# A change to a kernel

A Trainium2 kernel in Tile for eight cores. Each change is traced through the code before it is run; then its result is given, and at the end why.

## The inputs

From the reference program:

~~~python
D_MODEL = 2048
BATCH = 1
SEQ = 256
DEPTH = 2
RMS_EPS = 1e-6
GLA_WIDTH = D_MODEL // 2
GLA_HEADS = 4
GLA_KEY_WIDTH = GLA_WIDTH // 2
GLA_DK = GLA_KEY_WIDTH // GLA_HEADS
GLA_DV = GLA_WIDTH // GLA_HEADS
GLA_GATE_RANK = 16
GLA_GATE_TAU = 16.0
GLA_CHUNK = 64
GLA_SPLITS = (GLA_KEY_WIDTH, GLA_KEY_WIDTH, GLA_WIDTH, GLA_WIDTH, GLA_GATE_RANK)
GLA_COLS = sum(GLA_SPLITS)
RWKV_WIDTH = D_MODEL - GLA_WIDTH
RWKV_HEAD = 64
RWKV_HEADS = RWKV_WIDTH // RWKV_HEAD
RWKV_DECAY_LORA = max(32, int(round(1.8 * RWKV_WIDTH ** 0.5 / 32)) * 32)
RWKV_AAA_LORA = max(32, int(round(1.8 * RWKV_WIDTH ** 0.5 / 32)) * 32)
RWKV_GATE_LORA = max(32, int(round(0.6 * RWKV_WIDTH ** 0.8 / 32)) * 32)
RWKV_SPLITS = (RWKV_WIDTH, RWKV_WIDTH, RWKV_WIDTH, RWKV_DECAY_LORA, RWKV_AAA_LORA, RWKV_GATE_LORA)
RWKV_COLS = sum(RWKV_SPLITS)
RWKV_LN_EPS = RWKV_HEAD * 1e-5
MIX_IN_COLS = GLA_COLS + RWKV_COLS
MOBA_HEADS = 16
MOBA_HD = D_MODEL // MOBA_HEADS
MOBA_BLOCK = 256
~~~

The reference program's inputs, by name, type and shape, before any split over the cores:

~~~text
x: bfloat16 [1, 256, 2048]
norm_mix: bfloat16 [2, 2048]
norm_ffn: bfloat16 [2, 2048]
norm_final: bfloat16 [2048]
mix_in_w: bfloat16 [1, 2048, 6448]
gla_gate_w2: bfloat16 [1, 16, 512]
gla_gate_b: bfloat16 [1, 512]
gla_norm: bfloat16 [1, 256]
rwkv_mu: bfloat16 [1, 3360]
rwkv_w0: bfloat16 [1, 1024]
rwkv_w2: bfloat16 [1, 64, 1024]
rwkv_a0: bfloat16 [1, 1024]
rwkv_a2: bfloat16 [1, 64, 1024]
rwkv_g2: bfloat16 [1, 160, 1024]
rwkv_k_k: bfloat16 [1, 1024]
rwkv_k_a: bfloat16 [1, 1024]
rwkv_r_k: bfloat16 [1, 16, 64]
rwkv_ln_w: bfloat16 [1, 1024]
rwkv_ln_b: bfloat16 [1, 1024]
mix_out_w: bfloat16 [1, 2048, 2048]
attn_qkv_w: bfloat16 [1, 2048, 6144]
attn_out_w: bfloat16 [1, 2048, 2048]
ffn_gate_w: bfloat16 [2, 2048, 5632]
ffn_up_w: bfloat16 [2, 2048, 5632]
ffn_down_w: bfloat16 [2, 5632, 2048]
~~~

## The kernel

This version passes the check below. Parts that the changes do not touch are left out, as marked.

~~~python
import math
import numpy as np
from concourse import mybir
import concourse.bass as bass
AX = ("core_a", "core_b", "hbm")
BF = mybir.dt.bfloat16
F32 = mybir.dt.float32
U16 = mybir.dt.uint16
I32 = mybir.dt.int32
ACT = mybir.ActivationFunctionType
OP = mybir.AluOpType
XY = mybir.AxisListType
PE = mybir.EngineType.PE
G8 = [list(range(8))]
KAPPA = -0.6065306597126334
K2 = 0.5 * KAPPA
SYNC = mybir.DependencyInfo(mybir.DependencyClass.Sync, mybir.DependencyReason.DATA)
NOSYNC = mybir.DependencyInfo(mybir.DependencyClass.NoSync, mybir.DependencyReason.DATA)
def input_shard_spec():
    col = (None, None, AX)
    return {
        "mix_in_w": col, "mix_out_w": col, "attn_out_w": col,
        "ffn_gate_w": col, "ffn_up_w": col, "ffn_down_w": (None, AX, None),
        "norm_ffn": (None, AX), "norm_final": (AX,),
        "rwkv_w0": (None, AX), "rwkv_a0": (None, AX), "rwkv_k_k": (None, AX), "rwkv_k_a": (None, AX),
        "rwkv_ln_w": (None, AX), "rwkv_ln_b": (None, AX), "rwkv_r_k": (None, AX, None),
        "rwkv_w2": col, "rwkv_a2": col, "rwkv_g2": col,
        "gla_gate_w2": (None, None, ("core_a", "core_b")), "gla_gate_b": (None, ("core_a", "core_b")),
        "gla_norm": (None, "hbm"),
    }
EARLY = ("dl", "twa", "sqk", "th", "km", "rn", "kn", "am", "E2", "fk", "sg")
MERGE = ("n2", "d20", "d21", "d30", "d31", "dl00", "dl01", "dl10", "dl11", "X00", "X01", "X10", "X11")
def const_tables():
# ... lines 34 to 38 left out
    def blk(b):
        return (i[:, None] // b == i[None, :] // b).astype(np.float32)
    lev = []
    for b in (8, 16, 32, 64):
# ... lines 43 to 49 left out
    D = (s - (t + 128)).astype(np.float32)
    M = np.where(D <= 0, 0.0, -1e30).astype(np.float32)
# ... lines 52 to 58 left out
def kernel(tc, ins, outs):
# ... lines 60 to 67 left out
    V, S, T, GP = nc.vector, nc.scalar, nc.tensor, nc.gpsimd
    dma = nc.sync.dma_start
    NCB = cb_np.shape[1]
    with tc.sbuf_pool(name="wp", bufs=1) as wp, tc.sbuf_pool(name="sb", bufs=1) as sb, \
            tc.sbuf_pool(name="mx0", bufs=1) as mx0, tc.sbuf_pool(name="mx1", bufs=1) as mx1, \
            tc.psum_pool(name="ps", bufs=1) as psp:
        half = [0]
        bump = {}
        def ov(h, region, shape, dt, name):
            n = int(np.prod(shape[1:])) * (4 if dt == F32 else 2)
            o = bump.get((h, region), 6688 if region == "m" else 0)
            bump[(h, region)] = o + (n + 31) // 32 * 32
            return (mx0, mx1)[h].tile(shape, dt, name=name, offset=o)
        later_tiles = {}
        def lt(h, shape, dt, name):
            if (h, name) not in later_tiles:
                later_tiles[(h, name)] = ov(h, "l", shape, dt, f"{name}_l{h}")
            return later_tiles[(h, name)]
        def pt(name, bank):
            return psp.tile([128, 512], F32, name=name, tag=f"{bank}_{half[0]}")
        def ptb(name, bank):
            return psp.tile([128, 8, 128], BF, name=name, tag=f"{bank}_{half[0]}")
        def mm(out, lhsT, rhs, start=True, stop=True):
            return T.matmul(out, lhsT, rhs, start=start, stop=stop)
        def rsqrt_mean(y, ss, n, eps, nm):
            t = sb.tile([128, 2], F32, name="nt_" + nm)
            V.tensor_scalar(t[:, 0:1], ss, 0.5 / n, 0.5 * eps, OP.mult, OP.add)
            V.tensor_scalar(y.bitcast(I32), t[:, 0:1].bitcast(I32), -0.5, 1597463007.0 - 2.0 ** 22, OP.mult, OP.add)
            for _ in range(2):
                V.scalar_tensor_tensor(t[:, 1:2], y, t[:, 0:1], y, OP.mult, OP.mult)
                V.scalar_tensor_tensor(y, t[:, 1:2], 1.5, y, OP.subtract, OP.mult)
        g2 = nc.gpsimd.dma_start
        idt = sb.tile([128, 128], BF, name="idt")
        pr0 = sb.tile([16, 128], BF, name="pr0")
        x_sb = [sb.tile([128, 2048], BF, name=f"x_sb{h}", tag=f"t1{h}") for h in range(2)]
        wm = wp.tile([128, 16, 806], BF, name="wm", tag="w_a")
        def ld_wm(c):
            dma(out=wm[:, 2 * c:2 * c + 2, :], in_=ins["mix_in_w"][0, c * 256:(c + 1) * 256, :].rearrange("(k p) c -> p k c", p=128))
        dma(out=x_sb[0][:], in_=ins["x"][0, 0:128, :])
# ... lines 107 to 111 left out
        pr = sb.tile([18, 128], BF, name="pr")
# ... lines 113 to 121 left out
        for c in range(2, 8):
            if c == 6:
                dma(out=x_sb[1][:], in_=ins["x"][0, 128:256, :])
            ld_wm(c)
        ident = idt[:]
        cb = sb.tile([128, NCB], BF, name="cb")
        dma(out=cb[:], in_=cb_d[:, :])
        lw2 = sb.tile([128, 5, 128], BF, name="lw2")
        V.memset(lw2[:], 0.0)
# ... lines 131 to 135 left out
        fb = sb.tile([128, 640], BF, name="fb")
# ... lines 137 to 140 left out
        def wdma(out, in_):
            i = dma(out=out, in_=in_)
            if len(flight) >= 3:
                tc.add_manual_dep(i.ins, flight[-3].ins.name, SYNC, reason="throttle")
            elif flight_gate:
                tc.add_manual_dep(i.ins, flight_gate[0].ins.name, SYNC, reason="gate")
            flight.append(i)
        flight_gate = []
        wmo = wp.tile([128, 16, 256], BF, name="wmo", tag="w_o")
        wg, wu, wd = [None, None], [None, None], [None, None]
        def load_mo():
            for c in range(4):
                wdma(wmo[:, 4 * c:4 * c + 4, :], ins["mix_out_w"][0, c * 512:(c + 1) * 512, :].rearrange("(k p) c -> p k c", p=128))
        def load_ffn(l):
            wg[l] = [wp.tile([128, 2, 704], BF, name=f"wg{l}{c}", tag=f"w_g{c}") for c in range(8)]
            wu[l] = [wp.tile([128, 2, 704], BF, name=f"wu{l}{c}", tag=f"w_u{c}") for c in range(8)]
            for c in range(8):
                wdma(wg[l][c][:], ins["ffn_gate_w"][l, c * 256:(c + 1) * 256, :].rearrange("(k p) c -> p k c", p=128))
                wdma(wu[l][c][:], ins["ffn_up_w"][l, c * 256:(c + 1) * 256, :].rearrange("(k p) c -> p k c", p=128))
            wd[l] = wp.tile([128, 6, 2048], BF, name=f"wd{l}", tag="w_a")
            for k in range(5):
                wdma(wd[l][:, k, :], ins["ffn_down_w"][l, k * 128:(k + 1) * 128, :])
            wdma(wd[l][0:64, 5, :], ins["ffn_down_w"][l, 640:704, :])
        half[0] = 0
        S.preload_act_table_set("exp_and_others")
        p0 = ptb("p0", "b")
        T.transpose(p0[:, 0, 0:16], pr0[:, :], ident[0:16, 0:16])
        pb0 = sb.tile([128, 16], BF, name="pb0")
        V.tensor_copy(pb0[:], p0[:, 0, 0:16])
        hres = [sb.tile([128, 2, 128], F32, name=f"hres{h}") for h in range(2)]
        Pgb = wp.tile([128, 2, 8, 806], BF, name="Pgb", tag="w_p")
        Pg = [Pgb[:, h, :, :] for h in range(2)]
        xgb = sb.tile([128, 2, 16, 128], BF, name="xgb", tag="t2")
        xgs, pps, sss = {}, {}, {}
        def x_tr(h, c):
            half[0] = h
            p = ptb(f"xt{h}{c}", f"c{c}")
            for k in range(8):
                T.transpose(p[:, k, :], x_sb[h][:, (8 * c + k) * 128:(8 * c + k + 1) * 128], ident)
            V.tensor_tensor(xgb[:, h, 8 * c:8 * c + 8, :], p[:], pb0[:, 8 * c:8 * c + 8].unsqueeze(2).to_broadcast([128, 8, 128]), OP.mult)
        def x_ss(h):
            ss = sss[h] = sb.tile([128, 2], F32, name=f"ssx{h}")
            sq = (mx0, mx1)[h].tile([128, 2048], BF, name=f"sqx{h}", offset=2048)
            S.activation(sq[:], x_sb[h][:], ACT.Square, accum_out=ss[:, 0:1])
            rsqrt_mean(ss[:, 1:2], ss[:, 0:1], 2048, 1e-6, f"x{h}")
            half[0] = h
            pps[h] = [pt(f"pp{h}{j}", "bg"[j]) for j in range(2)]
        def proj_k(h, k):
            for j in range(2):
                mm(pps[h][j][:, 0:403], xgb[:, h, k, :], wm[:, k, j * 403:(j + 1) * 403], k == 0, k == 15)
        def proj_send(h):
            ss, pp = sss[h], pps[h]
            po = (mx0, mx1)[h].tile([128, 806], BF, name=f"po{h}", offset=6144)
            S.activation(po[:, 0:403], pp[0][:, 0:403], ACT.Copy, scale=ss[:, 1:2])
            i = V.tensor_scalar(po[:, 403:806], pp[1][:, 0:403], ss[:, 1:2], None, OP.mult)
            if h == 0:
                flight_gate.append(i)
            with tc.collective(replica_groups=G8, shared_outs=[Pg[h]], sems=1, stream=f"s{h}") as cc:
                i = cc.remote_dma_broadcast_einops(Pg[h], po[:], remote_sem=cc.sems[0], repeat="R p f -> S p R f")
                cc.wait_inc(cc.sems[0], i, acquire=[Pg[h]])
        def own_x(h):
            half[0] = h
            p = ptb(f"xr{h}", "g")
            for c in range(2):
                T.transpose(p[:, c, :], x_sb[h][:, bass.ds(pid * 256 + c * 128, 128)], ident)
            S.copy(hres[h][:], p[:, 0:2, :])
        x_ss(0)
        x_ss(1)
        with tc.manual_schedule(engines={PE}):
            x_tr(0, 0)
            x_tr(0, 1)
# ... lines 212 to 222 left out
            for k in range(6, 14):
                proj_k(1, k)
            half[0] = 0
            psw = ptb("psw", "c0")
            T.transpose(psw[:, 0, 0:18], pr[:, :], ident[0:18, 0:18])
            for k in range(14, 16):
                proj_k(1, k)
            proj_send(1)
        load_mo()
        load_ffn(0)
        half[0] = 0
        pf = sb.tile([128, 28], F32, name="pf")
        V.tensor_copy(pf[:, 0:18], psw[:, 0, 0:18])
        V.tensor_scalar(pf[:, 18:20], pf[:, 11:13], 0.5, None, OP.mult)
        V.tensor_scalar(pf[:, 20:21], pf[:, 14:15], 0.5, None, OP.mult)
        V.tensor_scalar(pf[:, 21:22], pf[:, 14:15], -0.5, 1.0, OP.mult, OP.add)
        V.memset(pf[:, 22:23], 10.0 * math.log(2.0))
        V.memset(pf[:, 23:24], -K2)
        V.memset(pf[:, 24:25], K2)
        V.memset(pf[:, 25:26], -0.5)
        V.memset(pf[:, 26:27], 0.5)
        V.memset(pf[:, 27:28], 64e-5)
        gc16 = sb.tile([128, 2], F32, name="gc16")
        V.memset(gc16[:, 0:1], -1.0 / 16)
        V.memset(gc16[:, 1:2], 1.0 / 16)
        rkb = sb.tile([128, 2], BF, name="rkb")
        V.tensor_scalar(rkb[:], cb[:, C_HM:C_HM + 2], pf[:, 15:16], None, OP.mult)
        ones_t = sb.tile([128, 128], F32, name="ones_t")
        V.memset(ones_t[:], 1.0)
# ... lines 252 to 254 left out
        minc = cb[:, C_M4 + 128:C_M4 + 256].bitcast(U16)
        one_b = cb[:, C_ONE:C_ONE + 1]
        stA = {}
        trw = [sb.tile([128, 6, 132], BF, name=f"trw{h}") for h in range(2)]
        V.memset(trw[0][:, :, 0:1], 0.0)
        attm_ = [sb.tile([128, 128], BF, name=f"attm{h}") for h in range(2)]
        sc4_ = [[sb.tile([128, 4, 128], BF, name=f"sc4{h}{j}") for j in range(2)] for h in range(2)]
        nd1_ = [sb.tile([128, 2, 128], BF, name=f"nd1{h}") for h in range(2)]
        CS_ = [sb.tile([128, 129], F32, name=f"CS{h}") for h in range(2)]
# ... lines 264 to 269 left out
        lns, tanhs, pins, later = {}, {}, {}, []
        def mixer(h, oT):
            half[0] = h
            P = Pg[h].rearrange("p r f -> p (r f)")
            attm, sc4, nd1, CS = attm_[h], sc4_[h], nd1_[h], CS_[h]
            def w(shape, dt, nm):
                reg = "e" if nm in EARLY else "t" if nm in MERGE else "m"
                return ov(h, reg, shape, dt, f"{nm}_{h}")
            def after(pin, i):
                if h == 1:
                    tc.add_manual_dep(i.ins, pins[pin].ins.name, NOSYNC, reason="order")
            def tanh(out, in_, **kw):
                i = S.activation(out, in_, ACT.Tanh, **kw)
                if h == 1:
                    for l in lns[0]:
                        tc.add_manual_dep(i.ins, l.ins.name, NOSYNC, reason="act table")
                tanhs.setdefault(h, []).append(i)
            def ln(out, in_, **kw):
                i = S.activation(out, in_, ACT.Ln, **kw)
                tc.add_manual_dep(i.ins, lnset.ins.name, NOSYNC, reason="act table")
                lns.setdefault(h, []).append(i)
# ... lines 291 to 293 left out
            if h == 1:
                tc.add_manual_dep(i.ins, pins["sc0"].ins.name, NOSYNC, reason="order")
# ... lines 296 to 311 left out
            def shift(j):
                V.scalar_tensor_tensor(lr[:, j, :], dl[:, j, :], pf[:, 5 + j:6 + j], tr[:, j, 1:129], OP.mult, OP.add)
# ... lines 314 to 358 left out
            for t_ in tanhs[h]:
                tc.add_manual_dep(lnset.ins, t_.ins.name, NOSYNC, reason="act table")
# ... lines 361 to 409 left out
            def evac(j, dst, src):
                if h == 0 and j == 1:
                    V.tensor_copy(dst, src)
                else:
                    S.copy(dst, src)
# ... lines 415 to 421 left out
            def grow(name, j, d, parts, extra=None):
                p = pt(name, f"c{j}")
                v = p[:, 0:384].rearrange("p (a t) -> p a t", a=3)
                with tc.manual_schedule(engines={PE}):
                    mm(v[:, 0:2, :], ident, d, True, False)
                    for a_ in range(2):
                        mm(v[:, a_, :], parts[a_][0], parts[a_][1], False, a_ == 1)
                    if extra:
                        mm(v[:, 2, :], extra[0], extra[1])
                return v
# ... lines 432 to 478 left out
            BB = w([128, 128], F32, "BB")
            LG = w([128, 128], F32, "LG")
# ... lines 481 to 485 left out
            for l in range(4):
                for j in range(2):
# ... lines 488 to 490 left out
                    if h == 1 and l == 0:
                        tc.add_manual_dep(i.ins, pins["op0"].ins.name, NOSYNC, reason="order")
                    if h == 1 and l == 1:
                        later.append(i)
                    X = w([128, 128], BF, f"X{l % 2}{j}")
# ... lines 496 to 513 left out
            U = w([128, 128], BF, "U")
# ... lines 515 to 544 left out
            tc.add_manual_dep(i.ins, lnset.ins.name, NOSYNC, reason="act table")
# ... lines 546 to 549 left out
            if h == 0:
# ... lines 551 to 554 left out
                srw = sb.tile([128, 128], F32, name="srw")
# ... lines 556 to 595 left out
            if h == 0:
# ... lines 597 to 604 left out
                sgl = sb.tile([128, 256], F32, name="sgl")
# ... lines 606 to 608 left out
            for c in range(2):
                i = T.transpose(pot[:, c, :], oc[:, c, :], ident)
                tc.add_manual_dep(i.ins, lasty.ins.name, NOSYNC, reason="order")
            pins[f"oT{h}"] = S.copy(oT[:], pot[:, 0:2, :])
        bias = sb.tile([128, 2, 256], F32, name="bias")
        def make_bias():
            cf = lt(0, [128, 512], F32, "cf")
            slo = sb.tile([128, 2], F32, name="slo")
            g2(out=cf[:], in_=cf_d[:, 0:512])
            g2(out=slo[:], in_=sl_d[bass.ds(pid, 1), :].to_broadcast([128, 2]))
            g2(out=fb[:, 384:640], in_=ins["norm_final"][:].unsqueeze(0).to_broadcast([128, 256]))
            for j in range(2):
                i = V.scalar_tensor_tensor(bias[:, j, :], cf[:, 0:256], slo[:, j:j + 1], cf[:, 256:512], OP.mult, OP.add)
                tc.add_manual_dep(i.ins, pins["ff00"].ins.name, NOSYNC, reason="order")
        def gather(h, dst, src):
            with tc.collective(replica_groups=G8, shared_outs=[dst], sems=1, stream=f"s{h}") as cc:
                i = cc.remote_dma_broadcast_einops(dst, src, remote_sem=cc.sems[0], repeat="R p f -> S p R f")
                cc.wait_inc(cc.sems[0], i, acquire=[dst])
        def a2a(h, dst, src):
            with tc.collective(replica_groups=G8, shared_outs=[dst], sems=1, stream=f"s{h}") as cc:
                i = cc.remote_dma_broadcast_einops(dst, src, remote_sem=cc.sems[0], rearrange="R p S f -> S p R f")
                cc.wait_inc(cc.sems[0], i, acquire=[dst])
        oTt = [sb.tile([128, 2, 128], BF, name=f"oT{h}") for h in range(2)]
        oAllb = sb.tile([128, 2, 8, 256], BF, name="oAllb", tag="t2")
        oAll = [oAllb[:, h, :, :] for h in range(2)]
        pay = [sb.tile([128, 258], BF, name=f"pay{h}") for h in range(2)]
        hAll = [lt(h, [128, 8, 258], BF, "hAll") for h in range(2)]
        zrt = [sb.tile([128, 8, 256], BF, name=f"zr{h}", tag=f"t1{h}") for h in range(2)]
        zt_ = [lt(h, [128, 8, 256], BF, "zt") for h in range(2)]
        zt = [zt_[h][:] for h in range(2)]
        zr = [zrt[h][:] for h in range(2)]
        def hi_lo(h, ss):
            V.tensor_copy(pay[h][:, 256:257], ss)
            V.tensor_tensor(pay[h][:, 257:258], ss, pay[h][:, 256:257], OP.subtract)
        def send_h(h, gcol):
            half[0] = h
            sqh = lt(h, [128, 256], BF, "sqh")
            for c in range(2):
                V.tensor_scalar(pay[h][:, c * 128:(c + 1) * 128], hres[h][:, c, :], pf[:, gcol[c]:gcol[c] + 1], None, OP.mult)
            for c in range(2):
                S.activation(sqh[:, c * 128:(c + 1) * 128], hres[h][:, c, :], ACT.Square)
            pss = pt(f"pss{h}", "b")
            with tc.manual_schedule(engines={PE}):
                for c in range(2):
                    mm(pss[:, 0:1], sqh[:, c * 128:(c + 1) * 128], one_b, c == 0, c == 1)
            hi_lo(h, pss[:, 0:1])
            gather(h, hAll[h][:], pay[h][:])
        def out_proj(h, wo, mixer_order):
            half[0] = h
            gather(h, oAll[h], oTt[h][:].rearrange("p c t -> p (c t)"))
            for c in range(2):
                p = pt(f"pop{h}{c}", f"c{c}")
                n = 0
                with tc.manual_schedule(engines={PE}):
                    for R in range(8):
                        for cc_ in range(2):
                            kt_ = cc_ * 8 + R if mixer_order else 2 * R + cc_
                            pins[f"op{h}"] = mm(p[:, 0:128], wo[:, kt_, c * 128:(c + 1) * 128], oAll[h][:, R, cc_ * 128:(cc_ + 1) * 128], n == 0, n == 15)
                            n += 1
                V.tensor_tensor(hres[h][:, c, :], p[:, 0:128], hres[h][:, c, :], OP.add)
        def rstd(h):
            half[0] = h
            r = sb.tile([128, 4], F32, name=f"r{h}")
            V.reduce_sum(r[:, 0:1], hAll[h][:, :, 256:258], axis=XY.XY)
            rsqrt_mean(r[:, 1:2], r[:, 0:1], 2048, 1e-6, f"r{h}")
            return r
        def ffn(h, l):
            half[0] = h
            r = rstd(h)
            V.tensor_scalar(r[:, 2:3], r[:, 1:2], 0.5, None, OP.mult)
            V.tensor_tensor(r[:, 3:4], r[:, 2:3], r[:, 1:2], OP.mult)
            act = lt(h, [128, 704], BF, "act")
            sgt = lt(h, [128, 704], F32, "sgt")
            for j in range(2):
                pgt = pt(f"pgt{h}", ("c0", "b")[j])
                pup = pt(f"pup{h}", ("c1", "g")[j])
                js = slice(j * 352, (j + 1) * 352)
                with tc.manual_schedule(engines={PE}):
                    for k in range(16):
                        xT = hAll[h][:, k // 2, (k % 2) * 128:(k % 2) * 128 + 128]
                        i = mm(pgt[:, 0:352], xT, wg[l][k // 2][:, k % 2, js], k == 0, k == 15)
                        pins.setdefault(f"ff{h}{l}", i)
                        if h == 1 and j == 1 and k == 0:
                            tc.add_manual_dep(i.ins, pins[f"ph0{l}"].ins.name, NOSYNC, reason="order")
                        mm(pup[:, 0:352], xT, wu[l][k // 2][:, k % 2, js], k == 0, k == 15)
                S.activation(sgt[:, js], pgt[:, 0:352], ACT.Tanh, scale=r[:, 2:3])
                V.scalar_tensor_tensor(sgt[:, js], sgt[:, js], 1.0, pgt[:, 0:352], OP.add, OP.mult)
                V.scalar_tensor_tensor(act[:, js], pup[:, 0:352], r[:, 3:4], sgt[:, js], OP.mult, OP.mult)
            pat_ = ptb(f"pact{h}", "c0")
            aT = lt(h, [128, 6, 128], BF, "aT")
            for k in range(6):
                n = 128 if k < 5 else 64
                T.transpose(pat_[0:n, k, :], act[:, k * 128:k * 128 + n], ident)
            S.copy(aT[:, 0:5, :], pat_[:, 0:5, :])
            V.tensor_copy(aT[0:64, 5, :], pat_[0:64, 5, :])
            zv = zt[h].rearrange("p s f -> p (s f)")
            for q in range(4):
                p = pt(f"pdn{h}{q}", ("c1", "b", "g", "c1")[q])
                with tc.manual_schedule(engines={PE}):
                    for k in range(6):
                        n = 128 if k < 5 else 64
                        i = mm(p[:], aT[0:n, k, :], wd[l][0:n, k, q * 512:(q + 1) * 512], k == 0, k == 5)
                        if h == 0 and l == 0 and q == 0 and k == 0:
                            tc.add_manual_dep(i.ins, pins["op1"].ins.name, NOSYNC, reason="order")
                if q % 2 == 0:
                    S.copy(zv[:, q * 512:(q + 1) * 512], p[:])
                else:
                    V.tensor_copy(zv[:, q * 512:(q + 1) * 512], p[:])
            a2a(h, zr[h], zt[h])
            ph = pt(f"ph{h}", "c0")
            with tc.manual_schedule(engines={PE}):
                if l == 0:
                    for c in range(2):
                        for R in range(8):
                            pins[f"ph{h}{l}"] = mm(ph[:, c * 128:(c + 1) * 128], zr[h][:, R, c * 128:(c + 1) * 128], ident, R == 0, R == 7)
                else:
                    for R in range(8):
                        pins[f"ph{h}{l}"] = mm(ph[:, 0:256], ident, zr[h][:, R, :], R == 0, R == 7)
            return ph
        kT = sb.tile([128, 2, 256], BF, name="kT")
        vT = [sb.tile([128, 256], BF, name=f"vT{h}") for h in range(2)]
        def attn(h):
            half[0] = h
            r = rstd(h)
            pqk, pvv = pt(f"pqk{h}", "c0"), pt(f"pvv{h}", "c1")
            with tc.manual_schedule(engines={PE}):
                for k in range(16):
                    xT = hAll[h][:, k // 2, (k % 2) * 128:(k % 2) * 128 + 128]
                    i = mm(pqk[:], xT, wqkv[:, k, 0:2, :].rearrange("p a c -> p (a c)"), k == 0, k == 15)
                    if h == 0 and k == 14:
                        tc.add_manual_dep(i.ins, pins["ph10"].ins.name, NOSYNC, reason="order")
                    mm(pvv[:, 0:256], xT, wqkv[:, k, 2, :], k == 0, k == 15)
            qk = lt(h, [128, 512], BF, "qk")
            V.tensor_scalar(qk[:], pqk[:], r[:, 1:2], None, OP.mult)
            S.activation(vT[h][:], pvv[:, 0:256], ACT.Copy, scale=r[:, 1:2])
            pq = ptb(f"pqT{h}", "b")
            for j in range(4):
                T.transpose(pq[:, j, :], qk[:, j * 128:(j + 1) * 128], ident)
            qT = lt(h, [128, 2, 128], BF, "qT")
            S.copy(qT[:], pq[:, 0:2, :])
            V.tensor_copy(kT[:, :, h * 128:(h + 1) * 128], pq[:, 2:4, :])
            nk = 128 * (h + 1)
            pl = pt(f"pl{h}", "g")
            plv = pl[:].rearrange("p (j s) -> p j s", j=2)
            for j in range(2):
                mm(plv[:, j, 0:nk], qT[:, j, :], kT[:, j, 0:nk])
            lg = lt(h, [128, 2, 256], F32, "lg")
            V.scalar_tensor_tensor(lg[:, :, 0:nk], plv[:, :, 0:nk], 128 ** -0.5, bias[:, :, 256 - nk:256], OP.mult, OP.add)
            mx = lt(h, [128, 2], F32, "mx")
            V.reduce_max(mx[:], lg[:, :, 0:nk], axis=XY.X)
            V.tensor_scalar(mx[:], mx[:], -1.0, None, OP.mult)
            pe_ = lt(h, [128, 2, 256], BF, "pe_")
            sm = lt(h, [128, 2], F32, "sm")
            for j in range(2):
                S.activation(pe_[:, j, 0:nk], lg[:, j, 0:nk], ACT.Exp, bias=mx[:, j:j + 1], accum_out=sm[:, j:j + 1])
            V.reciprocal(sm[:], sm[:])
            dg = lt(h, [128, 2, 128], BF, "dg")
            for j in range(2):
                V.tensor_scalar(dg[:, j, :], ident, sm[:, j:j + 1], None, OP.mult)
            ppt = pt(f"ppt{h}", "b")[:].rearrange("p (a t) -> p a t", a=4)
            for j in range(2):
                for b in range(h + 1):
                    mm(ppt[:, j * 2 + b, :], pe_[:, j, b * 128:(b + 1) * 128], dg[:, j, :])
            pT = lt(h, [128, 4, 128], BF, "pT")
            if h == 1:
                V.tensor_copy(pT[:], ppt[:, 0:4, :])
            else:
                for j in range(2):
                    V.tensor_copy(pT[:, 2 * j, :], ppt[:, 2 * j, :])
            po = pt(f"poa{h}", "c0")
            with tc.manual_schedule(engines={PE}):
                for j in range(2):
                    for b in range(h + 1):
                        mm(po[:, j * 128:(j + 1) * 128], vT[b][:, j * 128:(j + 1) * 128], pT[:, j * 2 + b, :], b == 0, b == h)
            S.copy(oTt[h][:], po[:, 0:256].rearrange("p (c t) -> p c t", c=2))
        def add_res(h, ph):
            V.tensor_tensor(hres[h][:], ph[:, 0:256].rearrange("p (c t) -> p c t", c=2), hres[h][:], OP.add)
        def final(h, htok, ph):
            half[0] = h
            hf = lt(h, [128, 256], F32, "hf")
            V.tensor_tensor(hf[:], ph[:, 0:256], htok[:].rearrange("p c t -> p (c t)"), OP.add)
            sqf = lt(h, [128, 256], BF, "sqh")
            ssf = sb.tile([128, 1], F32, name=f"ssf{h}")
            S.activation(sqf[:], hf[:], ACT.Square, accum_out=ssf[:])
            V.tensor_tensor(pay[h][:, 0:256], hf[:], fb[:, 384:640], OP.mult)
            hi_lo(h, ssf[:])
            gather(h, hAll[h][:], pay[h][:])
            r = rstd(h)
            o = osb_
            S.activation(o[:, h, 0:1024].rearrange("p (r f) -> p r f", r=4), hAll[h][:, 0:4, 0:256], ACT.Copy, scale=r[:, 1:2])
            V.tensor_scalar(o[:, h, 1024:2048].rearrange("p (r f) -> p r f", r=4), hAll[h][:, 4:8, 0:256], r[:, 1:2], None, OP.mult)
            dma(out=outs[0][0, h * 128:(h + 1) * 128, 0:1024], in_=o[:, h, 0:1024])
            nc.scalar.dma_start(out=outs[0][0, h * 128:(h + 1) * 128, 1024:2048], in_=o[:, h, 1024:2048])
        def res_tok(h):
            half[0] = h
            idf_t = lt(h, [128, 128], F32, "idf")
            V.tensor_copy(idf_t[:], ident)
            idf = idf_t[:]
            p = pt(f"prt{h}", "g")
            hb = lt(h, [128, 2, 128], F32, "htok")
            for c in range(2):
                T.transpose(p[:, c * 128:(c + 1) * 128], hres[h][:, c, :], idf)
            V.tensor_copy(hb[:], p[:, 0:256].rearrange("p (c t) -> p c t", c=2))
            return hb
        for h in range(2):
            mixer(h, oTt[h])
            out_proj(h, wmo, True)
            send_h(h, (2, 3))
        wqkv = wp.tile([128, 16, 3, 256], BF, name="wqkv", tag="w_p")
        for c in range(4):
            for j in range(3):
                wdma(wqkv[:, 4 * c:4 * c + 4, j, :],
                     ins["attn_qkv_w"][0, c * 512:(c + 1) * 512, bass.ds(pid * 256 + j * 2048, 256)].rearrange("(k p) c -> p k c", p=128))
        wao = wp.tile([128, 16, 256], BF, name="wao", tag="w_o")
        for c in range(4):
            wdma(wao[:, 4 * c:4 * c + 4, :], ins["attn_out_w"][0, c * 512:(c + 1) * 512, :].rearrange("(k p) c -> p k c", p=128))
        for h in range(2):
            ph = ffn(h, 0)
            if h == 0:
                for i in later:
                    tc.add_manual_dep(i.ins, pins["ff00"].ins.name, NOSYNC, reason="order")
            add_res(h, ph)
            send_h(h, (0, 1))
        make_bias()
        load_ffn(1)
        for h in range(2):
            attn(h)
            out_proj(h, wao, False)
            send_h(h, (4, 17))
        osb_ = sb.tile([128, 2, 2048], BF, name="o_sb", tag="t2")
        for h in range(2):
            ht = res_tok(h)
            ph = ffn(h, 1)
            final(h, ht, ph)
~~~

## The check

Each version is built for the chip and then run in the instruction-level simulator with its race detector on. The run must end, and the outputs must be finite and agree with the reference within bounds. A version can fail by a data race, a semaphore race, a deadlock, NaN or inf, wrong values, a read of memory that it has not written, or a refusal by the build. The simulator fills memory that was never written with NaN and refuses most reads of bytes that still belong to an earlier tile. Tile gives a tile its slot at its first write; tiles of one tag take their slots in the order in which the code first writes them, while other ready work may be reordered; a deadlock over slots is found when the kernel is built.

## Change 1, to the kernel above

~~~diff
--- before.py
+++ after.py
@@ -11,6 +11,7 @@
 OP = mybir.AluOpType
 XY = mybir.AxisListType
 PE = mybir.EngineType.PE
+ORD = {PE, mybir.EngineType.DVE, mybir.EngineType.Activation}
 G8 = [list(range(8))]
 KAPPA = -0.6065306597126334
 K2 = 0.5 * KAPPA
@@ -151,12 +152,13 @@
         def load_mo():
             for c in range(4):
                 wdma(wmo[:, 4 * c:4 * c + 4, :], ins["mix_out_w"][0, c * 512:(c + 1) * 512, :].rearrange("(k p) c -> p k c", p=128))
-        def load_ffn(l):
+        def load_gu(l):
             wg[l] = [wp.tile([128, 2, 704], BF, name=f"wg{l}{c}", tag=f"w_g{c}") for c in range(8)]
             wu[l] = [wp.tile([128, 2, 704], BF, name=f"wu{l}{c}", tag=f"w_u{c}") for c in range(8)]
             for c in range(8):
                 wdma(wg[l][c][:], ins["ffn_gate_w"][l, c * 256:(c + 1) * 256, :].rearrange("(k p) c -> p k c", p=128))
                 wdma(wu[l][c][:], ins["ffn_up_w"][l, c * 256:(c + 1) * 256, :].rearrange("(k p) c -> p k c", p=128))
+        def load_dn(l):
             wd[l] = wp.tile([128, 6, 2048], BF, name=f"wd{l}", tag="w_a")
             for k in range(5):
                 wdma(wd[l][:, k, :], ins["ffn_down_w"][l, k * 128:(k + 1) * 128, :])
@@ -229,7 +231,8 @@
                 proj_k(1, k)
             proj_send(1)
         load_mo()
-        load_ffn(0)
+        load_gu(0)
+        load_dn(0)
         half[0] = 0
         pf = sb.tile([128, 28], F32, name="pf")
         V.tensor_copy(pf[:, 0:18], psw[:, 0, 0:18])
@@ -640,113 +643,139 @@
         def hi_lo(h, ss):
             V.tensor_copy(pay[h][:, 256:257], ss)
             V.tensor_tensor(pay[h][:, 257:258], ss, pay[h][:, 256:257], OP.subtract)
-        def send_h(h, gcol):
+        def gcols(stage):
+            return ((2, 3), (0, 1), (4, 17))[stage]
+        phs = {}
+        def sqs(h, stage):
             half[0] = h
             sqh = lt(h, [128, 256], BF, "sqh")
+            g = gcols(stage)
+            S.activation(sqh[:].rearrange("p (c t) -> p c t", c=2), hres[h][:], ACT.Square)
             for c in range(2):
-                V.tensor_scalar(pay[h][:, c * 128:(c + 1) * 128], hres[h][:, c, :], pf[:, gcol[c]:gcol[c] + 1], None, OP.mult)
+                V.tensor_scalar(pay[h][:, c * 128:(c + 1) * 128], hres[h][:, c, :], pf[:, g[c]:g[c] + 1], None, OP.mult)
+        def pss(h):
+            half[0] = h
+            sqh = lt(h, [128, 256], BF, "sqh")
+            p = pt(f"pss{h}", "b")
             for c in range(2):
-                S.activation(sqh[:, c * 128:(c + 1) * 128], hres[h][:, c, :], ACT.Square)
-            pss = pt(f"pss{h}", "b")
+                mm(p[:, 0:1], sqh[:, c * 128:(c + 1) * 128], one_b, c == 0, c == 1)
+            hi_lo(h, p[:, 0:1])
+            gather(h, hAll[h][:], pay[h][:])
+        def og(h):
+            gather(h, oAll[h], oTt[h][:].rearrange("p c t -> p (c t)"))
+        def op(h, wo, mixer_order):
+            half[0] = h
+            ps_ = [pt(f"pop{h}{c}", f"c{c}") for c in range(2)]
             with tc.manual_schedule(engines={PE}):
                 for c in range(2):
-                    mm(pss[:, 0:1], sqh[:, c * 128:(c + 1) * 128], one_b, c == 0, c == 1)
-            hi_lo(h, pss[:, 0:1])
-            gather(h, hAll[h][:], pay[h][:])
-        def out_proj(h, wo, mixer_order):
-            half[0] = h
-            gather(h, oAll[h], oTt[h][:].rearrange("p c t -> p (c t)"))
+                    for n in range(16):
+                        R, cc_ = n // 2, n % 2
+                        kt_ = cc_ * 8 + R if mixer_order else 2 * R + cc_
+                        pins[f"op{h}"] = mm(ps_[c][:, 0:128], wo[:, kt_, c * 128:(c + 1) * 128], oAll[h][:, R, cc_ * 128:(cc_ + 1) * 128], n == 0, n == 15)
             for c in range(2):
-                p = pt(f"pop{h}{c}", f"c{c}")
-                n = 0
-                with tc.manual_schedule(engines={PE}):
-                    for R in range(8):
-                        for cc_ in range(2):
-                            kt_ = cc_ * 8 + R if mixer_order else 2 * R + cc_
-                            pins[f"op{h}"] = mm(p[:, 0:128], wo[:, kt_, c * 128:(c + 1) * 128], oAll[h][:, R, cc_ * 128:(cc_ + 1) * 128], n == 0, n == 15)
-                            n += 1
-                V.tensor_tensor(hres[h][:, c, :], p[:, 0:128], hres[h][:, c, :], OP.add)
+                V.tensor_tensor(hres[h][:, c, :], ps_[c][:, 0:128], hres[h][:, c, :], OP.add)
         def rstd(h):
             half[0] = h
             r = sb.tile([128, 4], F32, name=f"r{h}")
             V.reduce_sum(r[:, 0:1], hAll[h][:, :, 256:258], axis=XY.XY)
             rsqrt_mean(r[:, 1:2], r[:, 0:1], 2048, 1e-6, f"r{h}")
             return r
-        def ffn(h, l):
-            half[0] = h
-            r = rstd(h)
-            V.tensor_scalar(r[:, 2:3], r[:, 1:2], 0.5, None, OP.mult)
-            V.tensor_tensor(r[:, 3:4], r[:, 2:3], r[:, 1:2], OP.mult)
+        fst, rs_ = {}, {}
+        def rst(h, f):
+            r = rs_[h] = rstd(h)
+            if f:
+                V.tensor_scalar(r[:, 2:3], r[:, 1:2], 0.5, None, OP.mult)
+                V.tensor_tensor(r[:, 3:4], r[:, 2:3], r[:, 1:2], OP.mult)
+        def gu(h, l, j, k0, k1):
+            half[0] = h
+            if k0 == 0:
+                fst[h] = (pt(f"pgt{h}", ("c0", "b")[j]), pt(f"pup{h}", ("c1", "g")[j]))
+            pgt, pup = fst[h]
+            js = slice(j * 352, (j + 1) * 352)
+            with tc.manual_schedule(engines={PE}):
+                for k in range(k0, k1):
+                    xT = hAll[h][:, k // 2, (k % 2) * 128:(k % 2) * 128 + 128]
+                    i = mm(pgt[:, 0:352], xT, wg[l][k // 2][:, k % 2, js], k == 0, k == 15)
+                    pins.setdefault(f"ff{h}{l}", i)
+                    mm(pup[:, 0:352], xT, wu[l][k // 2][:, k % 2, js], k == 0, k == 15)
+        def silu(h, j):
             act = lt(h, [128, 704], BF, "act")
             sgt = lt(h, [128, 704], F32, "sgt")
-            for j in range(2):
-                pgt = pt(f"pgt{h}", ("c0", "b")[j])
-                pup = pt(f"pup{h}", ("c1", "g")[j])
-                js = slice(j * 352, (j + 1) * 352)
-                with tc.manual_schedule(engines={PE}):
-                    for k in range(16):
-                        xT = hAll[h][:, k // 2, (k % 2) * 128:(k % 2) * 128 + 128]
-                        i = mm(pgt[:, 0:352], xT, wg[l][k // 2][:, k % 2, js], k == 0, k == 15)
-                        pins.setdefault(f"ff{h}{l}", i)
-                        if h == 1 and j == 1 and k == 0:
-                            tc.add_manual_dep(i.ins, pins[f"ph0{l}"].ins.name, NOSYNC, reason="order")
-                        mm(pup[:, 0:352], xT, wu[l][k // 2][:, k % 2, js], k == 0, k == 15)
-                S.activation(sgt[:, js], pgt[:, 0:352], ACT.Tanh, scale=r[:, 2:3])
-                V.scalar_tensor_tensor(sgt[:, js], sgt[:, js], 1.0, pgt[:, 0:352], OP.add, OP.mult)
-                V.scalar_tensor_tensor(act[:, js], pup[:, 0:352], r[:, 3:4], sgt[:, js], OP.mult, OP.mult)
+            r = rs_[h]
+            pgt, pup = fst[h]
+            js = slice(j * 352, (j + 1) * 352)
+            S.activation(sgt[:, js], pgt[:, 0:352], ACT.Tanh, scale=r[:, 2:3])
+            V.scalar_tensor_tensor(sgt[:, js], sgt[:, js], 1.0, pgt[:, 0:352], OP.add, OP.mult)
+            V.scalar_tensor_tensor(act[:, js], pup[:, 0:352], r[:, 3:4], sgt[:, js], OP.mult, OP.mult)
+        def atr(h):
+            half[0] = h
+            act = lt(h, [128, 704], BF, "act")
             pat_ = ptb(f"pact{h}", "c0")
             aT = lt(h, [128, 6, 128], BF, "aT")
             for k in range(6):
                 n = 128 if k < 5 else 64
                 T.transpose(pat_[0:n, k, :], act[:, k * 128:k * 128 + n], ident)
-            S.copy(aT[:, 0:5, :], pat_[:, 0:5, :])
-            V.tensor_copy(aT[0:64, 5, :], pat_[0:64, 5, :])
+            S.copy(aT[:, 0:3, :], pat_[:, 0:3, :])
+            V.tensor_copy(aT[:, 3:6, :], pat_[:, 3:6, :])
+        def dn(h, l, q):
+            half[0] = h
+            aT = lt(h, [128, 6, 128], BF, "aT")
             zv = zt[h].rearrange("p s f -> p (s f)")
-            for q in range(4):
-                p = pt(f"pdn{h}{q}", ("c1", "b", "g", "c1")[q])
-                with tc.manual_schedule(engines={PE}):
-                    for k in range(6):
-                        n = 128 if k < 5 else 64
-                        i = mm(p[:], aT[0:n, k, :], wd[l][0:n, k, q * 512:(q + 1) * 512], k == 0, k == 5)
-                        if h == 0 and l == 0 and q == 0 and k == 0:
-                            tc.add_manual_dep(i.ins, pins["op1"].ins.name, NOSYNC, reason="order")
-                if q % 2 == 0:
-                    S.copy(zv[:, q * 512:(q + 1) * 512], p[:])
-                else:
-                    V.tensor_copy(zv[:, q * 512:(q + 1) * 512], p[:])
-            a2a(h, zr[h], zt[h])
-            ph = pt(f"ph{h}", "c0")
+            p = pt(f"pdn{h}{q}", ("c1", "b", "g", "c1")[q])
+            with tc.manual_schedule(engines={PE}):
+                for k in range(6):
+                    n = 128 if k < 5 else 64
+                    mm(p[:], aT[0:n, k, :], wd[l][0:n, k, q * 512:(q + 1) * 512], k == 0, k == 5)
+            if q % 2 == 0:
+                S.copy(zv[:, q * 512:(q + 1) * 512], p[:])
+            else:
+                V.tensor_copy(zv[:, q * 512:(q + 1) * 512], p[:])
+            if q == 3:
+                a2a(h, zr[h], zt[h])
+        def zsum(h, l):
+            half[0] = h
+            ph = phs[h] = pt(f"ph{h}", "c0")
             with tc.manual_schedule(engines={PE}):
                 if l == 0:
                     for c in range(2):
                         for R in range(8):
-                            pins[f"ph{h}{l}"] = mm(ph[:, c * 128:(c + 1) * 128], zr[h][:, R, c * 128:(c + 1) * 128], ident, R == 0, R == 7)
+                            mm(ph[:, c * 128:(c + 1) * 128], zr[h][:, R, c * 128:(c + 1) * 128], ident, R == 0, R == 7)
                 else:
                     for R in range(8):
-                        pins[f"ph{h}{l}"] = mm(ph[:, 0:256], ident, zr[h][:, R, :], R == 0, R == 7)
-            return ph
+                        mm(ph[:, 0:256], ident, zr[h][:, R, :], R == 0, R == 7)
+            if l == 0:
+                V.tensor_tensor(hres[h][:], ph[:, 0:256].rearrange("p (c t) -> p c t", c=2), hres[h][:], OP.add)
         kT = sb.tile([128, 2, 256], BF, name="kT")
         vT = [sb.tile([128, 256], BF, name=f"vT{h}") for h in range(2)]
-        def attn(h):
-            half[0] = h
-            r = rstd(h)
-            pqk, pvv = pt(f"pqk{h}", "c0"), pt(f"pvv{h}", "c1")
+        ast = {}
+        def qkv(h, k0, k1):
+            half[0] = h
+            if k0 == 0:
+                ast[h] = (pt(f"pqk{h}", "c0"), pt(f"pvv{h}", "c1"))
+            pqk, pvv = ast[h]
             with tc.manual_schedule(engines={PE}):
-                for k in range(16):
+                for k in range(k0, k1):
                     xT = hAll[h][:, k // 2, (k % 2) * 128:(k % 2) * 128 + 128]
-                    i = mm(pqk[:], xT, wqkv[:, k, 0:2, :].rearrange("p a c -> p (a c)"), k == 0, k == 15)
-                    if h == 0 and k == 14:
-                        tc.add_manual_dep(i.ins, pins["ph10"].ins.name, NOSYNC, reason="order")
+                    mm(pqk[:], xT, wqkv[:, k, 0:2, :].rearrange("p a c -> p (a c)"), k == 0, k == 15)
                     mm(pvv[:, 0:256], xT, wqkv[:, k, 2, :], k == 0, k == 15)
+            if k1 == 16:
+                r = rs_[h]
+                qk = lt(h, [128, 512], BF, "qk")
+                S.activation(qk[:, 0:256], pqk[:, 0:256], ACT.Copy, scale=r[:, 1:2])
+                V.tensor_scalar(qk[:, 256:512], pqk[:, 256:512], r[:, 1:2], None, OP.mult)
+                S.activation(vT[h][:], pvv[:, 0:256], ACT.Copy, scale=r[:, 1:2])
+        def pqt(h):
+            half[0] = h
             qk = lt(h, [128, 512], BF, "qk")
-            V.tensor_scalar(qk[:], pqk[:], r[:, 1:2], None, OP.mult)
-            S.activation(vT[h][:], pvv[:, 0:256], ACT.Copy, scale=r[:, 1:2])
             pq = ptb(f"pqT{h}", "b")
             for j in range(4):
                 T.transpose(pq[:, j, :], qk[:, j * 128:(j + 1) * 128], ident)
             qT = lt(h, [128, 2, 128], BF, "qT")
             S.copy(qT[:], pq[:, 0:2, :])
             V.tensor_copy(kT[:, :, h * 128:(h + 1) * 128], pq[:, 2:4, :])
+        def logits(h):
+            half[0] = h
+            qT = lt(h, [128, 2, 128], BF, "qT")
             nk = 128 * (h + 1)
             pl = pt(f"pl{h}", "g")
             plv = pl[:].rearrange("p (j s) -> p j s", j=2)
@@ -757,6 +786,9 @@
             mx = lt(h, [128, 2], F32, "mx")
             V.reduce_max(mx[:], lg[:, :, 0:nk], axis=XY.X)
             V.tensor_scalar(mx[:], mx[:], -1.0, None, OP.mult)
+        def soft(h):
+            nk = 128 * (h + 1)
+            lg, mx = lt(h, [128, 2, 256], F32, "lg"), lt(h, [128, 2], F32, "mx")
             pe_ = lt(h, [128, 2, 256], BF, "pe_")
             sm = lt(h, [128, 2], F32, "sm")
             for j in range(2):
@@ -765,40 +797,50 @@
             dg = lt(h, [128, 2, 128], BF, "dg")
             for j in range(2):
                 V.tensor_scalar(dg[:, j, :], ident, sm[:, j:j + 1], None, OP.mult)
-            ppt = pt(f"ppt{h}", "b")[:].rearrange("p (a t) -> p a t", a=4)
+        def ppt(h):
+            half[0] = h
+            pe_ = lt(h, [128, 2, 256], BF, "pe_")
+            dg = lt(h, [128, 2, 128], BF, "dg")
+            pp_ = pt(f"ppt{h}", "b")[:].rearrange("p (a t) -> p a t", a=4)
+            n = 0
             for j in range(2):
                 for b in range(h + 1):
-                    mm(ppt[:, j * 2 + b, :], pe_[:, j, b * 128:(b + 1) * 128], dg[:, j, :])
+                    mm(pp_[:, n, :], pe_[:, j, b * 128:(b + 1) * 128], dg[:, j, :])
+                    n += 1
             pT = lt(h, [128, 4, 128], BF, "pT")
-            if h == 1:
-                V.tensor_copy(pT[:], ppt[:, 0:4, :])
-            else:
-                for j in range(2):
-                    V.tensor_copy(pT[:, 2 * j, :], ppt[:, 2 * j, :])
+            V.tensor_copy(pT[:, 0:n, :], pp_[:, 0:n, :])
+        def poa(h):
+            half[0] = h
+            pT = lt(h, [128, 4, 128], BF, "pT")
             po = pt(f"poa{h}", "c0")
+            n = 0
             with tc.manual_schedule(engines={PE}):
                 for j in range(2):
                     for b in range(h + 1):
-                        mm(po[:, j * 128:(j + 1) * 128], vT[b][:, j * 128:(j + 1) * 128], pT[:, j * 2 + b, :], b == 0, b == h)
+                        mm(po[:, j * 128:(j + 1) * 128], vT[b][:, j * 128:(j + 1) * 128], pT[:, n, :], b == 0, b == h)
+                        n += 1
             S.copy(oTt[h][:], po[:, 0:256].rearrange("p (c t) -> p c t", c=2))
-        def add_res(h, ph):
-            V.tensor_tensor(hres[h][:], ph[:, 0:256].rearrange("p (c t) -> p c t", c=2), hres[h][:], OP.add)
-        def final(h, htok, ph):
+            og(h)
+        hts = {}
+        def fin1(h):
             half[0] = h
             hf = lt(h, [128, 256], F32, "hf")
-            V.tensor_tensor(hf[:], ph[:, 0:256], htok[:].rearrange("p c t -> p (c t)"), OP.add)
+            V.tensor_tensor(hf[:], phs[h][:, 0:256], hts[h][:].rearrange("p c t -> p (c t)"), OP.add)
             sqf = lt(h, [128, 256], BF, "sqh")
             ssf = sb.tile([128, 1], F32, name=f"ssf{h}")
             S.activation(sqf[:], hf[:], ACT.Square, accum_out=ssf[:])
             V.tensor_tensor(pay[h][:, 0:256], hf[:], fb[:, 384:640], OP.mult)
             hi_lo(h, ssf[:])
             gather(h, hAll[h][:], pay[h][:])
+        def fin2(h):
             r = rstd(h)
             o = osb_
-            S.activation(o[:, h, 0:1024].rearrange("p (r f) -> p r f", r=4), hAll[h][:, 0:4, 0:256], ACT.Copy, scale=r[:, 1:2])
-            V.tensor_scalar(o[:, h, 1024:2048].rearrange("p (r f) -> p r f", r=4), hAll[h][:, 4:8, 0:256], r[:, 1:2], None, OP.mult)
-            dma(out=outs[0][0, h * 128:(h + 1) * 128, 0:1024], in_=o[:, h, 0:1024])
-            nc.scalar.dma_start(out=outs[0][0, h * 128:(h + 1) * 128, 1024:2048], in_=o[:, h, 1024:2048])
+            def v(a, b):
+                return o[:, h, a * 256:b * 256].rearrange("p (r f) -> p r f", r=b - a)
+            S.activation(v(0, 3), hAll[h][:, 0:3, 0:256], ACT.Copy, scale=r[:, 1:2])
+            V.tensor_scalar(v(3, 8), hAll[h][:, 3:8, 0:256], r[:, 1:2], None, OP.mult)
+            nc.scalar.dma_start(out=outs[0][0, h * 128:(h + 1) * 128, 0:768], in_=o[:, h, 0:768])
+            dma(out=outs[0][0, h * 128:(h + 1) * 128, 768:2048], in_=o[:, h, 768:2048])
         def res_tok(h):
             half[0] = h
             idf_t = lt(h, [128, 128], F32, "idf")
@@ -809,34 +851,111 @@
             for c in range(2):
                 T.transpose(p[:, c * 128:(c + 1) * 128], hres[h][:, c, :], idf)
             V.tensor_copy(hb[:], p[:, 0:256].rearrange("p (c t) -> p c t", c=2))
-            return hb
-        for h in range(2):
-            mixer(h, oTt[h])
-            out_proj(h, wmo, True)
-            send_h(h, (2, 3))
+            hts[h] = hb
+        mixer(0, oTt[0])
+        og(0)
+        op(0, wmo, True)
+        sqs(0, 0)
+        pss(0)
+        mixer(1, oTt[1])
+        og(1)
         wqkv = wp.tile([128, 16, 3, 256], BF, name="wqkv", tag="w_p")
         for c in range(4):
             for j in range(3):
                 wdma(wqkv[:, 4 * c:4 * c + 4, j, :],
                      ins["attn_qkv_w"][0, c * 512:(c + 1) * 512, bass.ds(pid * 256 + j * 2048, 256)].rearrange("(k p) c -> p k c", p=128))
-        wao = wp.tile([128, 16, 256], BF, name="wao", tag="w_o")
-        for c in range(4):
-            wdma(wao[:, 4 * c:4 * c + 4, :], ins["attn_out_w"][0, c * 512:(c + 1) * 512, :].rearrange("(k p) c -> p k c", p=128))
-        for h in range(2):
-            ph = ffn(h, 0)
-            if h == 0:
-                for i in later:
-                    tc.add_manual_dep(i.ins, pins["ff00"].ins.name, NOSYNC, reason="order")
-            add_res(h, ph)
-            send_h(h, (0, 1))
+        rst(0, True)
+        gu(0, 0, 0, 0, 16)
+        for i in later:
+            tc.add_manual_dep(i.ins, pins["ff00"].ins.name, NOSYNC, reason="order")
+        silu(0, 0)
+        gu(0, 0, 1, 0, 16)
         make_bias()
-        load_ffn(1)
-        for h in range(2):
-            attn(h)
-            out_proj(h, wao, False)
-            send_h(h, (4, 17))
-        osb_ = sb.tile([128, 2, 2048], BF, name="o_sb", tag="t2")
-        for h in range(2):
-            ht = res_tok(h)
-            ph = ffn(h, 1)
-            final(h, ht, ph)
+        with tc.manual_schedule(engines=ORD):
+            silu(0, 1)
+            op(1, wmo, True)
+            wao = wp.tile([128, 16, 256], BF, name="wao", tag="w_o")
+            for c in range(4):
+                wdma(wao[:, 4 * c:4 * c + 4, :], ins["attn_out_w"][0, c * 512:(c + 1) * 512, :].rearrange("(k p) c -> p k c", p=128))
+            sqs(1, 0)
+            atr(0)
+            dn(0, 0, 0)
+            pss(1)
+            dn(0, 0, 1)
+            dn(0, 0, 2)
+            dn(0, 0, 3)
+            rst(1, True)
+            gu(1, 0, 0, 0, 10)
+            zsum(0, 0)
+            sqs(0, 1)
+            gu(1, 0, 0, 10, 16)
+            silu(1, 0)
+            gu(1, 0, 1, 0, 1)
+            pss(0)
+            gu(1, 0, 1, 1, 10)
+            rst(0, False)
+            qkv(0, 0, 16)
+            gu(1, 0, 1, 10, 16)
+            load_gu(1)
+            silu(1, 1)
+            pqt(0)
+            atr(1)
+            logits(0)
+            dn(1, 0, 0)
+            soft(0)
+            dn(1, 0, 1)
+            ppt(0)
+            dn(1, 0, 2)
+            poa(0)
+            dn(1, 0, 3)
+            load_dn(1)
+            op(0, wao, False)
+            sqs(0, 2)
+            zsum(1, 0)
+            pss(0)
+            sqs(1, 1)
+            res_tok(0)
+            pss(1)
+            rst(0, True)
+            gu(0, 1, 0, 0, 6)
+            rst(1, False)
+            qkv(1, 0, 16)
+            gu(0, 1, 0, 6, 8)
+            pqt(1)
+            gu(0, 1, 0, 8, 12)
+            logits(1)
+            gu(0, 1, 0, 12, 16)
+            soft(1)
+            silu(0, 0)
+            gu(0, 1, 1, 0, 3)
+            ppt(1)
+            gu(0, 1, 1, 3, 6)
+            poa(1)
+            gu(0, 1, 1, 6, 16)
+            silu(0, 1)
+            op(1, wao, False)
+            osb_ = sb.tile([128, 2, 2048], BF, name="o_sb", tag="t2")
+            sqs(1, 2)
+            atr(0)
+            dn(0, 1, 0)
+            pss(1)
+            dn(0, 1, 1)
+            res_tok(1)
+            dn(0, 1, 2)
+            dn(0, 1, 3)
+            rst(1, True)
+            gu(1, 1, 0, 0, 10)
+            zsum(0, 1)
+            fin1(0)
+            gu(1, 1, 0, 10, 16)
+            silu(1, 0)
+            gu(1, 1, 1, 0, 8)
+            fin2(0)
+            gu(1, 1, 1, 8, 16)
+            silu(1, 1)
+            atr(1)
+            for q in range(4):
+                dn(1, 1, q)
+            zsum(1, 1)
+            fin1(1)
+            fin2(1)
~~~

### Trace

1. The diff, in order:
- `ORD` adds a set of three engines: PE, DVE, Activation.
- `load_ffn` is split into `load_gu` (tags `w_g*`, `w_u*`) and `load_dn` (tag `w_a`).
- `send_h` becomes `sqs` (one Square over both columns of `hres`, plus `pay`) and `pss` (bank b, then `gather`).
- `out_proj` becomes `og` and `op`, on banks c0 and c1.
- `ffn` becomes `rst`, `gu`, `silu`, `atr`, `dn`, `zsum`; two order edges go. The split of the `aT` copy moves from 5+1 blocks to 3+3.
- `attn` becomes `qkv`, `pqt`, `logits`, `soft`, `ppt`, `poa`; `pT` is packed by a counter `n`.
- `final` becomes `fin1`, `fin2`, with output cut at 768 columns.
- The two-half loops become one listed order, mostly under `manual_schedule(engines=ORD)`.

2. Weight tags: does a reload come too early? `wao` (tag `w_o`) is created after `op(1, wmo, True)`, the last reader of `wmo`. `load_gu(1)` follows `gu(1, 0, 1, 10, 16)`, the last reader of `wg[0]` and `wu[0]`. `load_dn(1)` follows `dn(1, 0, 3)`. `wqkv` (tag `w_p`) follows both mixers, the readers of `Pgb`. In each case the overwriting load is written after the readers, so tracked dependencies point backwards. The `wdma` throttle waits on `flight[-3]`, always an earlier load in the list.

3. PSUM tags in half 0, run in the new order. c0_0: `pgt` (j=0), consumed by `silu(0, 0)`; `pact0`; `ph0`, consumed by the residual add; `pqk0`; `poa0`; `pop00`; `pgt` of layer 1. c1_0: `pup`, `pdn00`, `pdn03`, `pvv0`, `pop01`. b_0: `pgt` (j=1), `pdn01`, `pss0`, `pqT0`, `ppt0`, `pss0`. g_0: `pup`, `pdn02`, `pl0`, `prt0`. Each tile's consumers are written before the next tile of the tag is first written, so a fixed program order on PE, DVE and ACT closes no slot cycle here.

4. Half 1 the same way: c0_1 goes `pop10`, `pgt1`, `pact1`, `ph1`, `pqk1`, `poa1`, `pop10`. `gu(1, 0, 1, 0, 1)` opens b_1 and g_1 after `pss(1)` has been read by `hi_lo`. `gu(1, 0, 0, 10, 16)` continues `fst[1]` from the first call before any reassignment, because the tuple changes only at `k0 == 0`. For half 0, `gu(0, 1, 0, 0, 6)` to `12, 16` likewise keep one pair, and `silu(0, 0)` runs before `gu(0, 1, 1, 0, 3)` replaces it.

5. Statistic tiles: `rs_[h]` holds the newest `r`. `rst(0, False)` comes after `silu(0, 1)` of layer 0, `qkv(0, 0, 16)` reads it, and `rst(0, True)` comes later. `rst(1, False)` comes after `silu(1, 1)`. So no `silu` reads the version of `r` without columns 2 and 3.

6. Manual edges: `pins["op0"]` is set in `op(0, wmo, True)` before `mixer(1, ...)` looks it up. `pins["ff00"]` is set by `gu(0, 0, 0, 0, 16)` before the `later` loop and `make_bias()`. The `later` instructions of mixer 1 then wait for `ff00`, which needs `hAll[0]` and the weights, both available without mixer 1. No cycle shows. The removed `ph` and `op1` edges were NoSync ordering for the scheduler; the ORD order replaces them.

7. Attention packing: for h=0, n runs 0, 1; `pp_[:, 0:2, :]` is written by the two matmuls, copied to `pT[:, 0:2, :]`, and `poa` reads `pT` at n=0 and 1. For h=1, n runs 0 to 3, order j then b in both functions. The reads match the writes exactly.

8. Output: `v(0, 3)` covers columns 0 to 767 and `v(3, 8)` columns 768 to 2047; the two DMAs take the same ranges. `osb_` takes tag `t2` from `oAllb` after the last `op`, so that handover is also behind its readers. The one-instruction Square in `sqs` covers 256 columns of `sqh`, which `pss` reads.

9. Now `atr`. The writers of `pat_` are `T.transpose(pat_[0:n, k, :], act[:, k * 128:k * 128 + n], ident)` with `n = 128 if k < 5 else 64`. For k=0 to 4 all 128 partitions of blocks 0 to 4 are written, bytes 0 to 1279 of each partition. For k=5, `act` columns 640 to 703 give only partitions 0 to 63, bytes 1280 to 1535.

10. Who writes `pat_[64:128, 5, :]`? The new read is `V.tensor_copy(aT[:, 3:6, :], pat_[:, 3:6, :])`, all partitions of blocks 3, 4 and 5. The removed lines copied `pat_[:, 0:5, :]` and separately `pat_[0:64, 5, :]`, so they stayed inside what was written. No other instruction writes partitions 64 to 127 of block 5 under the name `pact0`. A transpose output of 64 partitions is two whole quadrants, so the rounding to quadrants that the Trainium skill gives in its PSUM page reaches no further partition; and it says the data of unwritten partitions are left alone in any case.

11. What lies there at the first `atr(0)`? Tag c0_0 held `pgt0` (j=0), whose matmuls wrote `pgt[:, 0:352]`, that is bytes 0 to 1407 on 128 partitions. So bytes 1280 to 1407 of partitions 64 to 127 still hold `pgt0`'s gate values, and the rest of the block belongs to older tiles of the bank or to nothing. The copy reads another tile's bytes.

12. Does this reach an output? `dn` uses `aT[0:n, k, :]` with n=64 at k=5, so the stale half of `aT` block 5 is never an operand. The values would come out right, but the check refuses the read itself, so harmless use does not close it. The operand shapes are legal for VectorE: a PSUM input, SBUF output, three blocks each side.

13. Weighing: left-out lines do not touch `atr`. Slot order, the ORD order, weight reloads and packing all close on printed lines. The read in `atr(0)` is certain on every schedule, since it depends on no timing, and comes well before any output. The forecast is a refused read of bytes that still belong to an earlier tile, at the DVE copy of blocks 3 to 5 in the first `atr(0)`.

Verdict before the run: it reads memory that it has not written, or goes out of bounds (chance of passing: 5 in 100).

### Result

The version read memory that it had not written, or went out of bounds.

~~~text
concourse.bass_interp.WorkerFailure: Worker process crashed during simulation: 2 (exit code 1), 3 (exit code 1), 5 (exit code 1), 6 (exit code 1), 8 (exit code 1)
Worker 2 raised RuntimeError: Attempt to read data for psum tensor pact0_1370 (id: 99) accessed memory that's potentially conflicting with
- pb00_528 (line 88, id: 20)
- pgt0_1231 (line 88, id: 93)
~~~

## Trying a fix

Steps 9 to 13 found this fault. The refused tile pact0_1370 (id 99) is atr(0)'s `pat_`; pgt0_1231 (id 93) is the `pgt` tile of step 11, whose bytes the copy of blocks 3 to 5 reads. The message also lists pb00_528 (id 20), an older tile of that bank.

~~~diff
--- before.py
+++ after.py
@@ -717,5 +717,6 @@
                 T.transpose(pat_[0:n, k, :], act[:, k * 128:k * 128 + n], ident)
             S.copy(aT[:, 0:3, :], pat_[:, 0:3, :])
-            V.tensor_copy(aT[:, 3:6, :], pat_[:, 3:6, :])
+            V.tensor_copy(aT[:, 3:5, :], pat_[:, 3:5, :])
+            V.tensor_copy(aT[0:64, 5, :], pat_[0:64, 5, :])
         def dn(h, l, q):
             half[0] = h
~~~

The copies now read blocks 3 and 4 on 128 partitions and block 5 on 64, exactly what the transposes write, and `dn` takes `aT[0:n, k, :]` with n = 64 at k = 5. All four calls of `atr` share the line. One more VectorE copy stays in program order and takes no space. What remains is a second fault in the long new order, hidden by the early stop: a deadlock over slots would have shown at the build, a race might not. Chance of passing: 84 in 100.

The patched version passed the check.

The pass confirms that the unwritten part of block 5 was the only fault the check found, and that the new order of `ORD` stands in the simulator; the patched version was not run on a chip. The patch cures the read at its source. It keeps the change's 3+3 split between the engines and gives up only the single VectorE copy, since block 5 needs its own instruction. It adds no ordering edge.

## Why change 1 failed

The check's own rule decides the case: most reads of bytes that still belong to an earlier tile are refused, this VectorE copy's among them, whether or not the values are used later. Before the change, the copies of `pat_[:, 0:5, :]` and `pat_[0:64, 5, :]` stopped where the transposes stopped. By the code only the checker objects, because `dn` never takes the stale half as an operand. The failing version was not run on a chip.

The trace in hindsight. Steps 9 to 11 decided it: the 64-partition transpose, the full-partition copy and the previous holder of the bank. The message settles what step 11 left open between "older tiles of the bank or to nothing": an older tile is named. Step 12's point that the values would come out right is supported by the code, but that version was not run past the read. Of steps 2 to 8, the first run bore out that no slot deadlock arises. The patched version passed with those lines unchanged, so their conclusions on reloads, order and packing hold under the check. Step 6 sees only the printed part of the mixer.

To carry over. When a copy out of a tile is re-split or merged over blocks, compare its partition and column ranges with what each writer fills, the short last block above all, even if later reads ignore the excess.
